# A change to a kernel

A Trainium2 kernel in Tile. Each change is traced through the code before it is run; then its result is given, and at the end why.

## The inputs

From the reference program:

~~~python
D_MODEL = 1024
BATCH = 1
SEQ = 256
DEPTH = 2
D_FF = 2816
EPS = 1e-6
NSA_HEADS = 8
NSA_KV_GROUPS = 2
HEAD_DIM = 64
NSA_WIDTH = NSA_HEADS * HEAD_DIM
KV_WIDTH = NSA_KV_GROUPS * HEAD_DIM
CMP_BLOCK = 32
CMP_STRIDE = 16
CMP_HIDDEN = 128
SLC_BLOCK = 64
RATIO = SLC_BLOCK // CMP_STRIDE
SLC_TOP_N = 16
WINDOW = 512
Q_BLOCK = 128
FORCE_BONUS = 1e4
CONV_WIDTH = 512
CONV_K = 3
IN_SIZES = (NSA_WIDTH, 3 * NSA_HEADS, KV_WIDTH, KV_WIDTH, KV_WIDTH, KV_WIDTH,
            KV_WIDTH, KV_WIDTH, CONV_WIDTH, CONV_WIDTH, CONV_WIDTH)
IN_COLS = sum(IN_SIZES)
IN_SPLITS = tuple(int(s) for s in np.cumsum(IN_SIZES)[:-1])
MIX_OUT = NSA_WIDTH + CONV_WIDTH
RWKV_HEAD = 64
RWKV_HEADS = D_MODEL // RWKV_HEAD
DECAY_LORA = 64
AAA_LORA = 64
GATE_LORA = 128
LNX_EPS = 64e-5
kernel_name = "hybrid_nsa_shortconv_rwkv7_macaron"
~~~

The reference program's inputs, by name, type and shape:

~~~text
x: float32 [1, 256, 1024]
l0_ffn1_pre_g: float32 [1024]
l0_ffn1_post_g: float32 [1024]
l0_ffn1_w_gate: float32 [1024, 2816]
l0_ffn1_w_up: float32 [1024, 2816]
l0_ffn1_w_down: float32 [2816, 1024]
l0_mix_pre_g: float32 [1024]
l0_mix_post_g: float32 [1024]
l0_w_in: float32 [1024, 2840]
l0_cmp_pe_k: float32 [32, 64]
l0_cmp_w1_k: float32 [2048, 128]
l0_cmp_w2_k: float32 [128, 64]
l0_cmp_pe_v: float32 [32, 64]
l0_cmp_w1_v: float32 [2048, 128]
l0_cmp_w2_v: float32 [128, 64]
l0_conv_w: float32 [3, 512]
l0_conv_b: float32 [512]
l0_w_out: float32 [1024, 1024]
l0_ffn2_pre_g: float32 [1024]
l0_ffn2_post_g: float32 [1024]
l0_ffn2_w_gate: float32 [1024, 2816]
l0_ffn2_w_up: float32 [1024, 2816]
l0_ffn2_w_down: float32 [2816, 1024]
l1_ffn1_pre_g: float32 [1024]
l1_ffn1_post_g: float32 [1024]
l1_ffn1_w_gate: float32 [1024, 2816]
l1_ffn1_w_up: float32 [1024, 2816]
l1_ffn1_w_down: float32 [2816, 1024]
l1_mix_pre_g: float32 [1024]
l1_mix_post_g: float32 [1024]
l1_mu: float32 [6, 1024]
l1_w_r: float32 [1024, 1024]
l1_w_k: float32 [1024, 1024]
l1_w_v: float32 [1024, 1024]
l1_w_o: float32 [1024, 1024]
l1_w0: float32 [1024]
l1_w_dec1: float32 [1024, 64]
l1_w_dec2: float32 [64, 1024]
l1_a0: float32 [1024]
l1_w_a1: float32 [1024, 64]
l1_w_a2: float32 [64, 1024]
l1_w_g1: float32 [1024, 128]
l1_w_g2: float32 [128, 1024]
l1_k_k: float32 [1024]
l1_k_a: float32 [1024]
l1_r_k: float32 [16, 64]
l1_lnx_g: float32 [1024]
l1_lnx_b: float32 [1024]
l1_ffn2_pre_g: float32 [1024]
l1_ffn2_post_g: float32 [1024]
l1_ffn2_w_gate: float32 [1024, 2816]
l1_ffn2_w_up: float32 [1024, 2816]
l1_ffn2_w_down: float32 [2816, 1024]
~~~

## The kernel

This version passes the check below. Parts that the changes do not touch are left out, as marked.

~~~python
from contextlib import ExitStack, contextmanager
from math import prod
import concourse.bass as bass
import concourse.tile as tile
from concourse import mybir
from concourse.masks import make_identity
F32 = mybir.dt.float32
F32R = mybir.dt.float32r
AF = mybir.ActivationFunctionType
ALU = mybir.AluOpType
AX = mybir.AxisListType.X
PSUM = bass.MemoryType.PSUM
P = 128
D = 1024
S = 256
KD = D // P
FF = 2816
KF = FF // P
EPS = 1e-6
KAPPA = 0.6065306597126334
def row_bcast(ap, n):
    return bass.AP(tensor=ap.tensor, offset=ap.offset, ap=[[0, P], [1, n]])
class Trunk:
    PIN = 15
    LAST = 4
    LEAD = (0, 4)
    SHQ = 2
    SH0 = 2
    PROJ = "fccfccccfcccmmfcmcfmmffcfcmfmfcmffcfffccmmmmffccc"
    ATT = "ffafaffafaffaaaafffaafffaafaaafaaafaafffaaafafafaffaffafffaafafafaafffaaafaaaafffffaffaafa"
    RE = 1
    VPIN = 5
    HSV = (0, 2, 3, 4, 7)
    HPIN = 1
    PRE = 14
    CA = 6
    CB = 11
    FILL = "vvvz-vvtvvvbvvvhth-vvvvtthvtvtvv-h-vv-h-"
    TAIL = ("vvvgvz0xxvxx0A00gAggsB0eA000aAy1a1y1a1aa1yBy11b1bb2B22b2B2b222ocpocc33cc33p3d/3dooddodqooo"
            "ooooooq")
    WIDE = (1, 3)
    MA = ()
    HP = ((1, 0),)
    def __init__(self, tc, A, es):
        self.tc, self.nc, self.A = tc, tc.nc, A
        pool = lambda name, bufs, **kw: es.enter_context(tc.tile_pool(name=name, bufs=bufs, **kw))
        self.const = pool("const", 1)
        self.nlo = 0
        self.lead = None
        self.raws = pool("raws", 4)
        self.up = pool("up", 18)
        self.bp = pool("bp", 8)
        self.xp = pool("xp", 4)
        self.small = pool("small", 1)
        self.gains = pool("gains", 2)
        self.ps_mm = pool("ps_mm", 4, space=PSUM)
        self.ps_fl = pool("ps_fl", 2, space=PSUM)
        self.ps_tr = pool("ps_tr", 2, space=PSUM)
        self.ident = self.const.tile([P, P], F32, name="ident")
        make_identity(self.nc, self.ident)
        self.nhalf = self.const.tile([P, 1], F32, name="nhalf")
        self.nc.vector.memset(self.nhalf, -0.5)
        self.x = [self.const.tile([P, D], F32, name=f"x{m}") for m in range(2)]
    def bank(self):
        return self.ps_mm.tile([P, 512], F32, name="mm")
    def fbank(self):
        return self.ps_fl.tile([P, 512], F32, name="fl")
    def tbank(self):
        return self.ps_tr.tile([P, 512], F32, name="tr")
    def u(self, dt=F32):
        return self.up.tile([P, 1024], dt, name="u")
    def b8(self, dt=F32):
        return self.bp.tile([P, 2048], dt, name="b8")
    def b8k(self, dt=F32):
        return self.b8(dt)[:, :2048].rearrange("p (k s) -> p k s", s=S)
    def xn(self):
        return self.xp.tile([P, 1024], F32, name="xn")
    def sm(self, name, *shape, bufs=1):
        return self.small.tile([P] + list(shape), F32, name=name, bufs=bufs)
    def behind(self, engine):
        traced = self.nc.cur_bb.bb.instructions
        return self.tc.issue_after(next(i for i in reversed(traced) if i.engine == engine))
    @contextmanager
    def pe_after(self, ins):
        traced = self.nc.cur_bb.bb.instructions
        n = len(traced)
        yield
        for i in traced[n:]:
            if i.engine == mybir.EngineType.PE:
                self.tc.add_manual_dep(i, ins.ins.name, mybir.DependencyInfo(
                    mybir.DependencyClass.Sync, mybir.DependencyReason.DATA))
    @contextmanager
    def pe_in_order(self):
        traced = self.nc.cur_bb.bb.instructions
        n = len(traced)
        yield
        prev = None
        for i in traced[n:]:
            if i.engine == mybir.EngineType.PE:
                if prev is not None:
                    self.tc.add_manual_dep(i, prev.name, mybir.DependencyInfo(
                        mybir.DependencyClass.NoSync, mybir.DependencyReason.DATA))
                prev = i
    def paced(self, main, fill):
        for ins in main:
            step = object()
            with self.pe_after(ins) if ins is not None else ExitStack():
                step = next(fill, step)
    def packed(self):
        t = self.small.tile([P, 1296], F32, name="pk")
        used = [0]
        def piece(*shape):
            o, n = used[0], prod(shape)
            used[0] += n
            assert used[0] <= 1296
            ap = t[:, o:o + n]
            return ap if len(shape) == 1 else ap.rearrange({2: "p (a b) -> p a b", 3: "p (a b c) -> p a b c"}[len(shape)],
                                                           **dict(zip("ab", shape)))
        return piece
    def load_x(self, m):
        for sl in self.HALF:
            self.nc.sync.dma_start(self.x[m][:, sl], self.A["x"][0, m * P:(m + 1) * P, sl])
    def store_x(self, m):
        if m < 0:
            return
        for sl in self.HALF:
            self.nc.sync.dma_start(self.A["out"][0, m * P:(m + 1) * P, sl], self.x[m][:, sl])
    def gain_cols(self, name):
        nc = self.nc
        row, col, pt = self.xn()[0:KD, 0:P], self.sm("gcol", KD), self.tbank()
        nc.sync.dma_start(row, self.A[name].rearrange("(k p) -> k p", p=P))
        nc.tensor.transpose(pt[:, :KD], row, self.ident[0:KD, 0:KD])
        nc.vector.tensor_copy(col, pt[:, :KD])
        return col
    def hl_tiles(self):
        return [self.b8(F32R).rearrange("p (k i s) -> p k i s", k=4, i=2) for _ in range(2)]
    def hl(self, t, k, s=slice(0, S)):
        return tuple(t[k // 4][:, k % 4, i, s] for i in range(2))
    def norm_in(self, gname):
        hilo = []
        def start(m, first=False):
            if m < 0:
                hilo.extend([(self.gain_cols if first else self.gain)(gname), *self.hl_tiles()])
                return
            g, *hl = hilo
            if g.shape[1] == KD:
                self.hT_split(self.pre_norm(m), hl, m, g)
            else:
                self.hT_split(self.pre_norm(m, g), hl, m)
        return hilo, start
    def gain(self, name):
        t = self.gains.tile([P, D], F32, name="gain")
        self.nc.sync.dma_start(t, row_bcast(self.A[name], D))
        return t
    def kview(self, name):
        return self.A[name].rearrange("(k p) f -> p k f", p=P)
    def split(self, src, hi, lo):
        self.nc.scalar.activation(hi, src, AF.Copy)
        return self.nc.vector.tensor_sub(lo, src, hi.bitcast(F32))
    def split_u(self, src):
        n = src.shape[1]
        hi, lo = (self.u(F32R)[:, :n * src.shape[2]].rearrange("p (a b) -> p a b", a=n) for _ in range(2))
        self.nlo += 1
        if n == 1 and src.shape[2] == 512:
            if self.nlo % 3 == 0:
                self.nc.vector.tensor_copy(hi, src)
                self.nc.gpsimd.tensor_sub(lo, src, hi.bitcast(F32))
            else:
                self.split(src, hi, lo)
            return hi, lo
        pool = self.share and self.nlo % self.share == 0
        self.nc.scalar.activation(hi, src, AF.Copy)
        ax = 1 if n > 1 else 2
        m = src.shape[ax] // (2 if pool else 1)
        for i in range(0, src.shape[ax], m):
            c = (slice(None),) * ax + (slice(i, i + m),)
            (self.nc.gpsimd if pool else self.nc.vector).tensor_sub(lo[c], src[c], hi[c].bitcast(F32))
        return hi, lo
    def load_w(self, src, nk, pieces, transfers=1):
        raw = self.raws.tile([P, nk, src.shape[2]], F32, name="raw")
        n = nk // transfers
        for i in range(0, nk, n):
            self.nc.sync.dma_start(raw[:, i:i + n, :], src[:, i:i + n, :])
        n = nk // pieces
        out = []
        for i in range(pieces):
            hi, lo = self.split_u(raw[:, i * n:(i + 1) * n, :])
            out += [(hi[:, k, :], lo[:, k, :]) for k in range(n)]
        return out
    def cols(self, src, spans):
        raw = self.raws.tile([P, KD, sum(w for _, w in spans)], F32, name="raw")
        o = 0
        for c, w in spans:
            self.nc.sync.dma_start(raw[:, :, o:o + w], src[:, :, c:c + w])
            o += w
        return raw
    def split_cols(self, raw, c0, n):
        nk = min(KD, 1024 // n)
        out = []
        for k0 in range(0, KD, nk):
            hi, lo = self.split_u(raw[:, k0:k0 + nk, c0:c0 + n])
            out += [(hi[:, k, :], lo[:, k, :]) for k in range(nk)]
        return out
    def mm3(self, out, a, b, start, stop):
        mm = self.nc.tensor.matmul
        mm(out, a[0], b[0], start=start, stop=False)
        mm(out, a[0], b[1], start=False, stop=False)
        mm(out, a[1], b[0], start=False, stop=stop)
    def rstd(self, ss, eps):
        nc = self.nc
        r, r2 = self.sm("rstd", 1, bufs=8), self.sm("rstd2", 1, bufs=8)
        nc.vector.scalar_tensor_tensor(r, ss[0], eps, ss[1], op0=ALU.add, op1=ALU.add)
        nc.gpsimd.tensor_tensor(r2, r, self.nhalf, op=ALU.pow)
        return r2
    HALF = (slice(0, 512), slice(512, 1024))
    def pre_norm(self, m, g=None):
        nc = self.nc
        xn, xg = self.xn(), self.x[m] if g is None else self.xn()
        ss = []
        for sl in self.HALF:
            ss.append(self.sm("ss", 1, bufs=8))
            nc.scalar.activation(xn[:, sl], self.x[m][:, sl], AF.Square, scale=1.0 / 32, accum_out=ss[-1])
            if g is not None:
                (nc.vector if m else nc.gpsimd).tensor_tensor(xg[:, sl], self.x[m][:, sl], g[:, sl], op=ALU.mult)
        r = self.rstd(ss, EPS)
        for sl in self.HALF:
            nc.vector.tensor_scalar(xn[:, sl], xg[:, sl], r, None, op0=ALU.mult)
        return xn
    def transposed(self, src, n):
        pt = self.tbank()
        for j in range(n):
            t = self.nc.tensor.transpose(pt[:, j * P:(j + 1) * P], src[:, j * P:(j + 1) * P], self.ident)
        self.last_tr = t.ins
        return pt[:, :n * P].rearrange("p (a b) -> p a b", b=P)
    def hT_split(self, xn, t, m, g=None):
        for h in range(2):
            pt = self.transposed(xn[:, h * 512:(h + 1) * 512], 4)
            hi, lo = (t[h][:, :, i, m * P:(m + 1) * P] for i in range(2))
            if g is None:
                self.split(pt, hi, lo)
                continue
            for i in range(4):
                k = h * 4 + i
                self.nc.scalar.activation(hi[:, i], pt[:, i, :], AF.Copy, scale=g[:, k:k + 1])
                self.nc.vector.scalar_tensor_tensor(lo[:, i], pt[:, i, :], g[:, k:k + 1], hi[:, i].bitcast(F32),
                                                    op0=ALU.mult, op1=ALU.subtract)
    def post_norm(self, m, g, half):
        nc = self.nc
        c = 0.5 if half else 1.0
        t, sq, ss = self.xn(), self.xn(), []
        def take(b):
            sl = self.HALF[len(ss)]
            ss.append(self.sm("ss", 1, bufs=8))
            nc.scalar.activation(sq[:, sl], b, AF.Square, scale=1.0 / (32 * c), accum_out=ss[-1])
            r = self.rstd(ss, EPS / (c * c)) if len(ss) == 2 else None
            nc.vector.tensor_mul(t[:, sl], b, g[:, sl])
            if r is not None:
                for sl in self.HALF:
                    nc.vector.scalar_tensor_tensor(self.x[m][:, sl], t[:, sl], r, self.x[m][:, sl],
                                                   op0=ALU.mult, op1=ALU.add)
        return take
    def out_proj(self, w, a, order, split, gname, half, after, by_k=False):
        ws = {}
        gpost = self.gain(gname)
        after(-1)
        yb = {}
        def fetch(i):
            if i < len(order) and order[i] not in ws:
                ws[order[i]], ws[order[i + 1]] = self.load_w(w(order[i]), 2, 2)
        def step(i, m, hh):
            k = order[i]
            fetch(i)
            b = ws[k][0][:, hh * 512:(hh + 1) * 512], ws[k][1][:, hh * 512:(hh + 1) * 512]
            if (m, hh) not in yb:
                yb[m, hh] = self.bank() if m else self.fbank()
            self.mm3(yb[m, hh], a(k, m), b, i == 0, i == len(order) - 1)
        for i in range(split):
            for m in range(2):
                for hh in range(2):
                    step(i, m, hh)
            yield
        tail = range(split, len(order))
        take = self.post_norm(0, gpost, half)
        steps = [(i, hh) for hh in range(2) for i in tail]
        if by_k:
            steps.sort()
            for i in (0, 2):
                fetch(i)
                yield
        for i, hh in steps:
            if by_k and i % 2 == 0:
                fetch(i + 4)
            step(i, 0, hh)
            if i == len(order) - 1:
                take(yb[0, hh])
            yield
        self.last_tr = None
        after(0)
        take = self.post_norm(1, gpost, half)
        n = len(order) - self.LAST
        steps = [(i, hh) for i in range(split, n) for hh in range(2)]
        steps += [(i, hh) for hh in range(2) for i in range(n, len(order))]
        with ExitStack() as es:
            for j, (i, hh) in enumerate(steps):
                if j == self.PIN and self.last_tr is not None:
                    es.enter_context(self.tc.issue_after(self.last_tr))
                step(i, 1, hh)
                if i == len(order) - 1 and hh == 0:
                    take(yb[1, 0])
                if j % 2:
# ... lines 311 to 314 left out
    def ffn(self, p):
        hilo, start = self.norm_in(p + "_pre_g")
        return start, lambda after: self.ffn_body(p, hilo[1:], after)
    def mm_wide(self, b, w, t):
        mm = self.nc.tensor.matmul
        for k in range(KD):
            x = t[k // 4][:, k % 4]
            b2 = b.rearrange("p (i s) -> p i s", i=2)
            if k < KD - 1:
                mm(b2, w[k][0], x, start=k == 0, stop=False)
                mm(b2[:, 0], w[k][1], x[:, 0], start=False, stop=False)
            else:
                mm(b2[:, 0], w[k][1], x[:, 0], start=False, stop=False)
                mm(b2, w[k][0], x, start=False, stop=True)
    def ffn_body(self, p, ht, after):
# ... lines 330 to 332 left out
        at = []
        def h(k, m):
            return self.hl(ht, k, slice(m * P, (m + 1) * P))
        def a(k, m):
            return tuple(t[:, k % 8, m * P:(m + 1) * P] for t in at[k // 8])
        at.append((self.b8k(F32R), self.b8k(F32R)))
        ws = [[], []]
        for j, src in enumerate((wg, wu)):
            for k in range(0, KD, 4):
                q = 4 if self.lead else 1
                ws[j] += self.load_w(src[:, k:k + 4, 0:512], 4, 2 * min(q, 2), q)
                if self.lead and (j, k) == self.LEAD:
                    self.lead()
                    self.lead = None
        for m in range(2):
# ... lines 348 to 353 left out
            nc.scalar.activation(sg, bg, AF.Silu)
            nc.vector.tensor_mul(aa, bu, sg)
            hi, lo = (t[:, 0:4, m * P:(m + 1) * P] for t in at[0])
            self.split(self.transposed(aa, 4), hi, lo)
        for kb in range(4, KF, 2):
            if kb % 8 == 0:
                at.append((self.b8k(F32R), self.b8k(F32R)))
            raws = [self.cols(src, [(kb * P, 2 * P)]) for src in (wg, wu)]
            t = self.xn()
            sg, aa = t[:, :512], t[:, 512:]
            for i in range(2):
                for raw, bank, dst in ((raws[0], self.fbank, sg), (raws[1], self.bank, aa)):
                    b, dst = bank(), dst[:, i * S:(i + 1) * S]
                    self.mm_wide(b, self.split_cols(raw, i * P, P), ht)
                    nc.scalar.activation(dst, b[:, S:], AF.Copy)
                    nc.vector.tensor_add(dst, b[:, :S], dst)
            nc.scalar.activation(sg, sg, AF.Silu)
            nc.vector.tensor_mul(aa, aa, sg)
            hi, lo = (t[:, kb % 8:kb % 8 + 2, :] for t in at[kb // 8])
            self.split(aa.rearrange("p (a b) -> p a b", b=S), hi, lo)
        for _ in self.out_proj(lambda k: wd[:, k:k + 2, :], a, list(range(KF)), 14, p + "_post_g", True, after):
            pass
    def l0_mix(self):
        hilo, start = self.norm_in("l0_mix_pre_g")
        return start, lambda after: self.l0_body(hilo[1:], after)
    def l0_body(self, ht, after):
        nc, A = self.nc, self.A
        self.share = self.SHQ
        V, T, G, SC = nc.vector, nc.tensor, nc.gpsimd, nc.scalar
        ident = self.ident
        H, NB = 8, 32
        BIG = 1e30
# ... lines 386 to 389 left out
        def h(k, m):
            return self.hl(ht, k, slice(m * P, (m + 1) * P))
        def hh(k):
            return self.hl(ht, k)
        def gather(b, pairs):
            for k, (x, y) in enumerate(pairs):
                self.mm3(b, x, y, k == 0, k == KD - 1)
                if k % 2 and k < KD - 1:
                    yield
        pk1 = self.b8()[:, :1536]
# ... lines 400 to 415 left out
        raw, vw = self.cols(win, [(920, P), (1176, P)]), []
        rawg = self.cols(win, [(512, 24)])
        for k0 in range(0, KD, 3):
            n = min(3, KD - k0)
            hi, lo = (self.u(F32R)[:, :n * 280].rearrange("p (a b) -> p a b", a=n) for _ in range(2))
            for src, c in ((raw, slice(0, 256)), (rawg, slice(256, 280))):
                self.split(src[:, k0:k0 + n, :], hi[:, :, c], lo[:, :, c])
            vw += [(hi[:, k, :], lo[:, k, :]) for k in range(n)]
        def queries(m):
            b = self.fbank()
            yield from gather(b, [(h(k, m), qw[k]) for k in range(KD)])
            q = self.xn()[:, :512]
            SC.activation(q.rearrange("p (r g d) -> p r g d", g=2, r=4), b.rearrange("p (g r d) -> p r g d", g=2, r=4),
                          AF.Copy, scale=0.125)
            yield
            t = (slice(None), slice(None), slice(m * P, (m + 1) * P))
            V.tensor_copy(qT[t], self.transposed(q, 4))
            SC.activation(qhl[0][t], qT[t], AF.Copy)
            G.tensor_sub(qhl[1][t], qT[t], qhl[0][t].bitcast(F32))
            yield
        def vals(m):
            b = self.fbank()
            yield from gather(b[:, :280], [(h(k, m), vw[k]) for k in range(KD)])
            SC.activation(val[m], b[:, :256].rearrange("p (a b) -> p a b", b=P), AF.Copy)
            e = pk(3, H)
            SC.activation(e, b[:, 256:280].rearrange("p (a b) -> p b a", b=3), AF.Copy)
            eg.append(e)
            yield
        def keys():
# ... lines 445 to 453 left out
            for e in eg:
                SC.activation(e, e, AF.Exp, scale=-1.0)
                G.tensor_scalar(e, e, 1.0, None, op0=ALU.add)
            yield
        def masks():
            bias.append(self.b8()[:, :2048].rearrange("p (h s) -> p h s", h=H))
            dm = self.xn()
            dist, madd = dm[:, 0:S], dm[:, S:2 * S]
            G.iota(dist, pattern=[[-1, S]], base=P, channel_multiplier=1, allow_small_or_imprecise_dtypes=True)
            V.tensor_scalar(madd, dist, 0.0, None, op0=ALU.is_ge)
            V.tensor_scalar(madd, madd, BIG, -BIG, op0=ALU.mult, op1=ALU.add)
            for i in range(H):
                V.scalar_tensor_tensor(bias[0][:, i, :], dist, -slopes[i], madd, op0=ALU.mult, op1=ALU.add)
                yield
            G.iota(cdist, pattern=[[P, 2], [-16, NB]], base=-31, channel_multiplier=1,
                   allow_small_or_imprecise_dtypes=True)
            V.tensor_scalar(cval, cdist, 0.0, None, op0=ALU.is_ge)
            V.tensor_scalar(cadd, cval, BIG, -BIG, op0=ALU.mult, op1=ALU.add)
            for i in range(H):
                V.scalar_tensor_tensor(cbias[:, :, i, :], cdist, -slopes[i], cadd, op0=ALU.mult, op1=ALU.add)
            yield
        def features():
            raw = self.cols(win, [(536, 256)])
            w = [self.split_cols(raw, i * P, P) for i in range(2)]
            for n in "kv":
                w1[n] = self.raws.tile([P, 16, P], F32, name="raw")
# ... lines 480 to 510 left out
        def compress():
            ga, hb = {}, {}
            for n in "kv":
                hb[n] = self.bank()
                for j in range(16):
                    T.matmul(hb[n][:, :33], w1[n][:, j, :], kd[n][:, j:j + 8 * 32 + 1:8], start=j == 0, stop=j == 15)
                    if j % 4 == 3 and j < 15:
                        yield
                pc = pk(1)
                V.tensor_copy(pc, hb[n][:, 32:33])
                t = pk(2, 2, 15)
                u, u2 = t[:, 0], t[:, 1]
                V.tensor_scalar(u, hb[n][:, :32].rearrange("p (a b) -> p a b", b=16)[:, :, :15], pc, None, op0=ALU.add)
                V.tensor_mul(u2, u, u)
                V.tensor_scalar(u2, u2, 0.044715, 1.0, op0=ALU.mult, op1=ALU.add)
                V.tensor_mul(u2, u2, u)
                SC.activation(u2, u2, AF.Tanh, scale=0.7978845608028654)
                ga[n] = pk(2, NB)
                G.memset(ga[n], 0.0)
                V.tensor_scalar(u2, u2, 1.0, 0.5, op0=ALU.add, op1=ALU.mult)
                V.tensor_mul(ga[n][:, :, :15], u2, u)
                yield
# ... lines 533 to 550 left out
        def combine(m, i, ob):
            V.tensor_mul(cf[m][:, i, :], sums[m][:, i, :], eg[m][:, i, :])
            V.reciprocal(cf[m][:, i, :], cf[m][:, i, :])
            first = oa[m] is None
            if first:
                oa[m] = self.u().rearrange("p (w h d) -> p w h d", w=2, d=64)
            dst = oa[m][:, 0 if first else 1]
            V.tensor_mul(dst, ob.rearrange("p (a b) -> p a b", b=64), cf[m][:, i, :, None].to_broadcast([P, H, 64]))
            if not first:
                V.tensor_add(oa[m][:, 0], oa[m][:, 0], dst)
        def attend(m):
            L = (m + 1) * P
# ... lines 563 to 565 left out
            else:
                todo = [[(br, h0 + r) for r in range(2) for br in range(2)] for h0 in range(0, H, 2)]
            nm = [self.sm("nm", H, bufs=4) for _ in range(2)]
            def scores(pieces):
                b = self.bank()
# ... lines 571 to 577 left out
                for i, (br, h) in enumerate(pieces):
                    V.tensor_tensor_reduce(s[:, i * L:(i + 1) * L], b[:, i * L:(i + 1) * L], bias[0][:, h, S - L:],
                                           1.0, -3.0e38, ALU.add, ALU.max, nm[br][:, h:h + 1])
                h0, h1 = pieces[0][1], pieces[-1][1] + 1
                for br in sorted({br for br, _ in pieces}):
                    V.tensor_scalar(nm[br][:, h0:h1], nm[br][:, h0:h1], -1.0, None, op0=ALU.mult)
                for i, (br, h) in enumerate(pieces):
                    SC.activation(s[:, i * L:(i + 1) * L], s[:, i * L:(i + 1) * L], AF.Exp, bias=nm[br][:, h:h + 1],
                                  accum_out=sums[m][:, 1 + br, h:h + 1])
                return s, pT
            def turn(s, pT):
                SC.activation(pT.rearrange("p (a b) -> p a b", b=P), self.transposed(s, 4), AF.Copy)
            def apply(pieces, pT):
                for i, (br, h) in enumerate(pieces):
                    if br not in o:
                        o[br] = self.bank()
                    g = h // 4
                    for c in range(m + 1):
                        j = i * (m + 1) + c
                        T.matmul(o[br][:, h * 64:(h + 1) * 64], pT[:, j * P:(j + 1) * P],
                                 val[c][:, br, g * 64:(g + 1) * 64], start=c == 0, stop=c == m)
                    if h + 1 == H:
                        combine(m, 1 + br, o[br])
            n, sp = len(todo), {}
            for i in range(n + 2):
                if i < n:
# ... lines 604 to 611 left out
        def attend_cmp(m):
# ... lines 613 to 617 left out
            for g in range(2):
                V.tensor_add(sc[:, g * 4:g * 4 + 4, :], b[:, :H * NB].rearrange("p (r g n) -> p g r n", g=2, n=NB)[:, g],
                             cbias[:, m, g * 4:g * 4 + 4, :])
            mx = self.sm("cmx", H, bufs=2)
            V.tensor_reduce(mx, sc, axis=AX, op=ALU.max)
            V.tensor_sub(sc, sc, mx[:, :, None].to_broadcast([P, H, NB]))
            SC.activation(sc, sc, AF.Exp)
            V.tensor_mul(sc, sc, cval[:, m:m + 1, :].to_broadcast([P, H, NB]))
            V.tensor_reduce(sums[m][:, 0, :], sc, axis=AX, op=ALU.add)
            V.tensor_scalar(sums[m][:, 0, :], sums[m][:, 0, :], 1e-30, None, op0=ALU.max)
            yield
# ... lines 629 to 638 left out
        def finish(m):
            s = (slice(None), slice(0, 4), slice(m * P, (m + 1) * P))
            self.split(self.transposed(oa[m][:, 0].rearrange("p a b -> p (a b)"), 4), mhi[s], mlo[s])
            yield
        def conv():
            for i0 in range(0, 4, 2):
                raws = [self.cols(win, [(1304 + s * 512 + i0 * P, 256)]) for s in (1, 2, 0)]
                for i in range(i0, i0 + 2):
# ... lines 647 to 649 left out
                    for j in range(3):
# ... lines 651 to 655 left out
                        elif j == 1:
                            V.tensor_mul(z[:, 2:], b, cc)
                            SC.activation(y, z[:, 2:], AF.Identity, scale=ccol[:, i, 2:3], bias=ccol[:, i, 3:4])
                            V.scalar_tensor_tensor(y, z[:, 1:S + 1], ccol[:, i, 1:2], y, op0=ALU.mult, op1=ALU.add)
                            V.scalar_tensor_tensor(y, z[:, 0:S], ccol[:, i, 0:1], y, op0=ALU.mult, op1=ALU.add)
                        else:
                            V.tensor_mul(y, b, y)
                            self.split(y, mhi[:, 4 + i, :], mlo[:, 4 + i, :])
                        yield
        def a(k, m):
            return mhi[:, k, m * P:(m + 1) * P], mlo[:, k, m * P:(m + 1) * P]
        def seq(*gens):
            for g in gens:
                yield from g
        w1, w2, bias = {}, {}, []
        for _ in seq(queries(0), vals(0)):
            pass
# ... lines 673 to 691 left out
    def l1_mix(self):
        st = {}
        def start(m):
            if m < 0:
                self.l1_setup(st)
            else:
                self.l1_start(st, m)
        return start, lambda after: self.l1_body(st, after)
    def l1_setup(self, st):
        nc, A = self.nc, self.A
        V, T, G = nc.vector, nc.tensor, nc.gpsimd
# ... lines 703 to 715 left out
        V.tensor_scalar(cols[:, :, 14:15], cols[:, :, 9:10], 0.5, None, op0=ALU.mult)
        V.tensor_scalar(cols[:, :, 15:16], cols[:, :, 9:10], -0.5, 1.0, op0=ALU.mult, op1=ALU.add)
        lw1 = self.raws.tile([P, 2, KD, P], F32, name="raw")
        st["da"], st["mda"] = lw1[:, 0], lw1[:, 1]
# ... lines 720 to 726 left out
    def l1_mixin(self, st, out, i, k, t0, n):
        self.nc.vector.scalar_tensor_tensor(out, st["xx"][:, k, t0:t0 + n], st["cols"][:, k, i:i + 1],
                                            st["hT"][:, k, t0:t0 + n], op0=ALU.mult, op1=ALU.add)
    def l1_vraw(self, st, hh, i):
        raw = st["vraw"][hh, i] = self.raws.tile([P, 4, 512], F32, name="raw")
        self.nc.sync.dma_start(raw, self.kview("l1_w_v")[:, i * 4:i * 4 + 4, hh * 512:(hh + 1) * 512])
    def l1_start(self, st, m):
        V, SC = self.nc.vector, self.nc.scalar
# ... lines 735 to 739 left out
        xn = self.pre_norm(m, st["g"])
# ... lines 741 to 750 left out
    def l1_xv(self, st, m):
        for k in range(KD):
            self.l1_mixin(st, st["xv"][:, k, m * P:(m + 1) * P], 3, k, m * P, P)
    def l1_body(self, st, after):
# ... lines 755 to 757 left out
        V, T, G, SC = nc.vector, nc.tensor, nc.gpsimd, nc.scalar
        ident = self.ident
        NC, CH, C = 8, 4, 64
# ... lines 761 to 776 left out
        sel = self.small.tile([P, NC, 16], F32R, name="sel")
# ... lines 778 to 784 left out
        def lora_da(m):
            b = self.bank()[:, :P]
            s = slice(m * P, (m + 1) * P)
            for k in range(KD):
                T.matmul(b, st["da"][:, k, :], hT[:, k, s], start=k == 0, stop=False)
            for k in range(KD):
                T.matmul(b, st["mda"][:, k, :], xx[:, k, s], start=False, stop=k == KD - 1)
            SC.activation(hid[lo, s], b[lo], AF.Tanh)
            SC.activation(hid[hi, s], b[hi], AF.Copy)
        VT, ZV = [], []
        def values(hh, m):
            if len(VT) == hh:
                VT.append(self.gains.tile([P, 2, 512], F32, name="gain"))
            b = self.bank()
            for k in range(KD):
                if k % 4 == 0 and (hh, k // 4) not in st["vraw"]:
                    self.l1_vraw(st, hh, k // 4)
                T.matmul(b, st["xv"][:, k, m * P:(m + 1) * P], st["vraw"][hh, k // 4][:, k % 4, :],
                         start=k == 0, stop=k == KD - 1)
                yield
            b3, v3 = (t.rearrange("p (h d) -> p h d", d=64) for t in (b, VT[hh][:, m, :]))
            vm = vmean[:, m, hh * 8:hh * 8 + 8]
            z3 = lambda j: ZV[m][hi, j, hh * 8:hh * 8 + 8, :]
            bc = lambda j: vm[half[j], :, None].to_broadcast([64, 8, 64])
            if hh * m:
                SC.activation(VT[hh][:, m, :], b, AF.Copy)
                V.tensor_reduce(vm, b3, axis=AX, op=ALU.add)
                V.tensor_scalar(vm, vm, -1.0 / 64, None, op0=ALU.mult)
                for j in range(2):
                    V.tensor_add(z3(j), v3[half[j]], bc(j))
                yield
                return
            for h in range(8):
                SC.activation(v3[:, h], b3[:, h], AF.Copy, accum_out=vm[:, h:h + 1])
            SC.activation(vm, vm, AF.Copy, scale=-1.0 / 64)
            for j in range(2):
                if hh + m:
                    for h in range(8):
                        SC.activation(z3(j)[:, h], v3[half[j], h], AF.Identity, bias=vm[half[j], h:h + 1])
                else:
                    G.tensor_tensor(z3(j), v3[half[j]], bc(j), op=ALU.add)
            yield
        def run(*gens):
            for g in gens:
                for _ in g:
                    pass
        kr_ = [self.b8()[:, :2048].rearrange("p (c j s) -> p c j s", c=4, j=CH) for _ in range(2)]
        def zv_tile():
            ZV.append(self.b8()[:, :2048].rearrange("p (j h d) -> p j h d", j=2, h=16))
            G.memset(ZV[-1][lo], 0.0)
        zv_tile()
        BK = lambda c: gk[c // 4][:, c % 4]
        KR = lambda c: kr_[c // 4][:, c % 4]
        lora_da(0)
        v = values(0, 0)
        for i in range(KD + 1):
            with self.tc.issue_after(self.last_tr) if i >= self.VPIN and self.last_tr is not None else ExitStack():
                next(v, None)
        lora_da(1)
# ... lines 844 to 846 left out
        raw = self.cols(wr, [(0, 2 * P)])
# ... lines 848 to 852 left out
        lw2 = self.raws.tile([P, 2, 1024], F32, name="raw")
# ... lines 854 to 857 left out
        def mixed(i):
            for hh in range(2):
                t = self.xn().rearrange("p (a b) -> p a b", b=S)
                for j in range(4):
                    self.l1_mixin(st, t[:, j, :], i, hh * 4 + j, 0, S)
                yield t
        def xsplit(i):
            out = []
            for t in mixed(i):
                h_, l_ = self.split_u(t)
                out += [(h_[:, j, :], l_[:, j, :]) for j in range(4)]
            return out
        def sblock(ws, x):
            b = self.bank()
            for k in range(KD):
                self.mm3(b[:, :S], ws[k], x[k], k == 0, k == KD - 1)
            return b[:, :S]
        xr = xsplit(0)
        xg = self.b8k()
        def mixes():
            for k in range(KD):
# ... lines 879 to 886 left out
            for k in range(KD):
                self.l1_mixin(st, st["xv"][:, k, P:], 3, k, P, P)
                self.l1_mixin(st, xg[:, k, :], 5, k, 0, S)
                if k % 2:
                    yield
        xk, mx_ = [], mixes()
        for c in range(NC):
            b = sblock(rw.pop(c), xr)
            SC.activation(KR(c)[:, :, 64:128], m4(b), AF.Copy)
            for n in range(c + 1, min(c + 1 + self.RE, NC)):
                if n not in rw:
                    if n % 2 == 0:
                        raw = self.cols(wr, [(n * P, 2 * P)])
                    rw[n] = self.split_cols(raw, (n % 2) * P, P)
            with self.behind(mybir.EngineType.DVE):
                next(mx_, None)
                if c > 3:
# ... lines 904 to 909 left out
        dt = self.gains.tile([P, 1024], F32, name="gain")
        dt4 = dt.rearrange("p (t j h) -> p t j h", j=2, h=16)
        AM = []
        def kstep(c, kw):
# ... lines 914 to 920 left out
            for ps, dst, o in ((lo, cz4[:, :, 1:], W0), (hi, m4(ta), A0)):
                b = self.fbank()
                T.matmul(b[:, :S], lw2[ps, 0, cs], hid[ps, :], start=True, stop=True)
                SC.activation(dst, m4(b[:, :S]), AF.Tanh, scale=0.5, bias=col(o))
            G.memset(cz4[:, :, 0:1], 0.0)
            G.tensor_scalar(cz4[:, :, 1:], cz4[:, :, 1:], 0.5, 0.5, op0=ALU.mult, op1=ALU.add)
            V.tensor_tensor_scan(cz, rst, cz, 0.0, ALU.mult, ALU.add)
            SC.activation(m4(ep), cz4[:, :, 1:], AF.Exp, scale=KAPPA)
            SC.activation(cz, cz, AF.Exp, scale=-KAPPA)
            G.tensor_scalar(ff[:, c, :], cz4[:, :, 64], 1.0, None, op0=ALU.mult)
            G.tensor_scalar(ku, ta, col(KA), col(KB), op0=ALU.mult, op1=ALU.add)
            V.scalar_tensor_tensor(ta, ta, 1.0, ep, op0=ALU.add, op1=ALU.mult)
            b = sblock(kw, xk)
            SC.activation(kr, b, AF.Copy, scale=col(KK))
            SC.activation(sp[:, :S], b, AF.Square, scale=col(KK))
            V.tensor_mul(ku, b, ku)
            kap, r = KR(c)[:, :, 0:64], KR(c)[:, :, 64:128]
# ... lines 938 to 944 left out
        def head_sums(c):
            for i in range(2):
                t = T.matmul(hs[0:16, :], sel[:, c, :], hsp[:, c % 2, i], start=c + i == 0, stop=c + i == NC)
            return t.ins
        def head_split(c, sp):
            for o in (0, S):
                h_, l_ = (hsp[:, c % 2, i, o:o + S] for i in range(2))
                SC.activation(h_, sp[:, o:o + S], AF.Copy)
                (V if c in self.HSV else G).tensor_sub(l_, sp[:, o:o + S], h_.bitcast(F32))
        def gram(c):
            t = self.u().rearrange("p (q j s) -> p q j s", q=2, j=CH)
            AM.append(t)
            b = [self.bank().rearrange("p (j s) -> p j s", j=CH) for _ in range(2)]
            for j in range(CH):
# ... lines 959 to 962 left out
            for g in range(2):
                for h_ in range(2):
                    s = slice(h_ * 32, h_ * 32 + 32)
                    d = slice(g * 64 + h_ * 32, g * 64 + h_ * 32 + 32)
                    for q in range(2):
                        src = t[s, q, 2 * g:2 * g + 2, s].rearrange("p j t -> p t j")
                        dst = dt4[d, :, :, 2 * c + q]
                        if q:
                            SC.activation(dst, src, AF.Copy)
                        else:
                            V.tensor_copy(dst, src)
        for c in range(NC):
            if c % 2 == 0:
# ... lines 976 to 996 left out
        def bonus():
            SC.activation(t16[0:16, S:], hs[0:16, S:], AF.Copy)
            for g in range(2):
                SC.activation(rn[lo, 2 * g:2 * g + 2, :], rnc[half[g]].rearrange("p (j h) -> p j h", j=2), AF.Copy)
            b = self.bank()
            for m in range(2):
                T.transpose(b[:, m * 16:m * 16 + 16], t16[0:16, S + m * P:S + (m + 1) * P], ident[0:16, 0:16])
            SC.activation(bon, b[:, 0:32].rearrange("p (m h) -> p m h", m=2), AF.Copy)
            yield
        XT, X1 = [], []
        def base():
            li, xi = self.xn(), self.xn()
            SC.activation(xi, ones.to_broadcast([P, 1024]), AF.Copy, scale=0.0)
            V.memset(xi[:, 0:1024:33], 1.0)
            V.transpose(li, dt)
# ... lines 1012 to 1018 left out
            for j in range(31):
# ... lines 1020 to 1024 left out
                for e, _, row, col, t in act:
                    e.tensor_tensor(t, col, row, op=ALU.mult)
                ins = [e.tensor_tensor(x, x, t, op=ALU.subtract) for e, x, _, _, t in act]
                yield ins[0]
            xt, xs = self.u(), self.u()
            V.transpose(xs.rearrange("p (j h) -> p j h", h=32), xi.rearrange("p (i j) -> p j i", j=32))
# ... lines 1031 to 1034 left out
        def spread(g):
            xs, xt = xc
            x1 = xs
            if g:
                x1 = self.xn()
                SC.activation(x1[0:32, :], xs[64:96, :], AF.Copy)
            X1.append(x1[0:32, :].rearrange("p (j h) -> p h j", h=32))
            SC.activation(XT[g][0:32, :, 0:32], xt[g * 64:g * 64 + 32], AF.Copy)
            return V.tensor_copy(XT[g][32:64, :, 32:64], xt[g * 64 + 32:g * 64 + 64])
        def x64(g):
            mid = slice(32, 64)
            tt = self.xn()[mid].rearrange("p (j h s) -> p j h s", j=2, s=32)
            for j in range(2):
                b = self.tbank()[mid].rearrange("p (h s) -> p h s", s=32)
                for h in range(16):
                    T.matmul(b[:, h, :], AM[h // 2][0:32, h % 2, 2 * g + j, 32:64], X1[g][:, j * 16 + h, :],
                             start=True, stop=True)
                ins = V.tensor_mul(tt[:, j], b, rn[mid, 2 * g + j, :, None].to_broadcast([32, 16, 32]))
                yield ins
            for j in range(2):
                b = self.tbank()[0:32].rearrange("p (h s) -> p h s", s=32)
# ... lines 1056 to 1058 left out
                if g:
                    SC.activation(dst, b, AF.Copy, scale=-1.0)
                else:
                    V.tensor_scalar(dst, b, -1.0, None, op0=ALU.mult)
                yield
        tok = []
        def tokens():
            for j in range(CH - 1):
                t = self.u().rearrange("p (c d) -> p c d", c=NC)
                tok.append(t)
                for hf in range(2):
                    b = self.tbank().rearrange("p (c d) -> p c d", c=4)
                    for i in range(4):
                        T.transpose(b[:, i, :], BK(hf * 4 + i)[:, j, :], ident)
                    SC.activation(t[:, hf * 4:hf * 4 + 4, :], b, AF.Copy)
                    yield
        LG, QG, lnx = {}, {}, []
        def gate_in():
            b = self.bank()[:, :S]
            for k in range(KD):
                T.matmul(b, g1[:, k, :], xg[:, k, :], start=k == 0, stop=k == KD - 1)
                if k % 2:
                    yield
            SC.activation(hg, b, AF.Tanh, scale=0.5)
            G.tensor_scalar(hg, hg, 0.5, 0.5, op0=ALU.mult, op1=ALU.add)
            yield
        def gates():
            for m in range(2):
                LG[m] = self.u()
                for hh in range(2):
                    b = self.fbank()
                    sl = slice(hh * 512, (hh + 1) * 512)
                    T.matmul(b, hg[:, m * P:(m + 1) * P], wg2[:, sl], start=True, stop=True)
                    if hh:
                        SC.activation(LG[m][:, sl], b, AF.Copy)
                    else:
                        V.tensor_copy(LG[m][:, sl], b)
                    yield
        def affine(m):
            if not lnx:
                lnx.append(self.raws.tile([P, 2, 1024], F32, name="raw"))
# ... lines 1100 to 1103 left out
            for hh in range(2):
                sl = slice(hh * 512, (hh + 1) * 512)
                G.tensor_tensor(qg[:, sl].rearrange("p (h d) -> p h d", d=64),
                                VT[hh][:, m, :].rearrange("p (h d) -> p h d", d=64),
                                bon[:, m, hh * 8:hh * 8 + 8, None].to_broadcast([P, 8, 64]), op=ALU.mult)
                G.tensor_tensor(qg[:, sl], qg[:, sl], lnx[0][:, 1, sl], op=ALU.add)
                yield
                G.tensor_tensor(qg[:, sl], qg[:, sl], lg[:, sl], op=ALU.mult)
                G.tensor_tensor(lg[:, sl], lg[:, sl], lnx[0][:, 0, sl], op=ALU.mult)
                yield
        state = self.u().rearrange("p (q c i) -> p q c i", q=2, c=NC)
        for q in range(2):
            G.memset(state[half[1 - q], q], 0.0)
        YB = {}
        def chain(j):
# ... lines 1119 to 1129 left out
            for h in range(2):
                for c in range(4 * h, 4 * h + 4):
                    for q in range(2):
                        T.matmul(kb[h][lo, c % 4, q, :], AM[c][:, q, j, 0:64], zv(c, q),
                                 start=not j and c % 4 + q == 0, stop=c % 4 + q == 4)
                V.scalar_tensor_tensor(u4[lo, ch[h]], kb[h][lo], -1.0,
                                       rn[lo, j, hd[h], None].to_broadcast([64, 8, 64]).rearrange("p (c q) i -> p c q i", q=2),
# ... lines 1137 to 1165 left out
            for h in range(2):
                for c in range(4 * h, 4 * h + 4):
                    for q in range(2):
                        T.matmul(kb[h][hi, c % 4, q, :], AM[c][:, q, j, 64:128], zv(c, q),
                                 start=not j and c % 4 + q == 0, stop=c % 4 + q == 4)
                yield
        mx, ys = [], {}
        def chunk_norm(j):
            m, jj = j // 2, j % 2
            if m not in ys:
                ys[m] = self.xn()
            var, rs = self.sm("var", 16, bufs=2), self.sm("rs", 16, bufs=2)
            for h in range(2):
                if j in self.WIDE:
                    y2 = ys[m][hi, h * 512:h * 512 + 512]
                    SC.activation(y2.rearrange("p (c q i) -> p c q i", c=4, q=2), YB[j][h][hi], AF.Square, scale=0.125)
                    V.tensor_reduce(var[hi, h * 8:h * 8 + 8], y2.rearrange("p (n i) -> p n i", i=64), axis=AX, op=ALU.add)
                    yield
                    continue
                for n in range(8):
                    SC.activation(ys[m][hi, n * 64:n * 64 + 64], YB[j][h][hi, n // 2, n % 2, :], AF.Square, scale=0.125,
                                  accum_out=var[hi, h * 8 + n:h * 8 + n + 1])
                yield
            v, r, t = var[hi], rs[hi], self.sm("root", 16, bufs=2)[hi]
            V.tensor_scalar(v, v, 64e-5, None, op0=ALU.add)
            SC.activation(t, v, AF.Sqrt)
            V.reciprocal(r, t)
            V.tensor_mul(t, r, r)
            V.scalar_tensor_tensor(t, t, -0.5, v, op0=ALU.mult, op1=ALU.mult)
            V.scalar_tensor_tensor(r, t, 1.5, r, op0=ALU.add, op1=ALU.mult)
            yield
            for h in range(2):
                hd = slice(8 * h, 8 * h + 8)
                if (j, h) in self.MA:
                    for n in range(8):
                        SC.activation(ys[m][half[jj], h * 512 + n * 64:h * 512 + n * 64 + 64], YB[j][h][hi, n // 2, n % 2, :],
                                      AF.Copy, scale=rs[hi, h * 8 + n:h * 8 + n + 1])
                    yield
                    continue
# ... lines 1205 to 1208 left out
        def head_out(m):
            y = ys[m]
            for h in range(2):
                sl = slice(h * 512, h * 512 + 512)
                e = G if (m, h) in self.HP else V
                e.tensor_tensor(y[:, sl], y[:, sl], LG[m][:, sl], op=ALU.mult)
                e.tensor_tensor(y[:, sl], y[:, sl], QG[m][:, sl], op=ALU.add)
            yield
            self.hT_split(y, mx, m)
            yield
        def seq(*gens):
            for g in gens:
                yield from g
        def a(k, m):
            return self.hl(mx, k, slice(m * P, (m + 1) * P))
        def zeros():
            for _ in range(2):
                XT.append(self.b8()[:, :2048].rearrange("p (h t) -> p h t", t=64))
                SC.activation(XT[-1][32:64, :, 0:32], ones[32:64, :, None].to_broadcast([32, 32, 32]), AF.Copy, scale=0.0)
                yield
        parts = dict(b=bonus(), t=tokens(), v=seq(values(0, 1), values(1, 0), values(1, 1)), h=gate_in(), z=zeros(), g=gates())
        def fill():
            for p in self.FILL:
                if p in parts:
                    next(parts[p])
                yield
# ... lines 1235 to 1241 left out
        def late(g, first=0):
            E = mybir.EngineType
            for _ in range(first):
                next(g)
                yield
            for _ in iter(int, 1):
                with self.behind(E.DVE), self.behind(E.Activation), self.behind(E.Pool):
                    if next(g, g) is g:
                        return
                yield
        def spread1():
            spread(1)
            SC.activation(self.sm("root", 16, bufs=2)[:, 0:1], ones, AF.Sqrt)
            yield
# ... lines 1256 to 1259 left out
        parts |= dict(x=x64(0), y=x64(1), s=late(spread1()), e=late(parts["v"]), p=late(head_out(0)), q=head_out(1),
                      A=late(affine(0)), B=late(affine(1)), o=late(out))
# ... lines 1262 to 1278 left out
        def lead():
            t.load_x(1)
            start(1)
# ... lines 1282 to 1284 left out
_INS = ['x', 'l0_ffn1_pre_g', 'l0_ffn1_post_g', 'l0_ffn1_w_gate', 'l0_ffn1_w_up', 'l0_ffn1_w_down', 'l0_mix_pre_g', 'l0_mix_post_g', 'l0_w_in', 'l0_cmp_pe_k', 'l0_cmp_w1_k', 'l0_cmp_w2_k', 'l0_cmp_pe_v', 'l0_cmp_w1_v', 'l0_cmp_w2_v', 'l0_conv_w', 'l0_conv_b', 'l0_w_out', 'l0_ffn2_pre_g', 'l0_ffn2_post_g', 'l0_ffn2_w_gate', 'l0_ffn2_w_up', 'l0_ffn2_w_down', 'l1_ffn1_pre_g', 'l1_ffn1_post_g', 'l1_ffn1_w_gate', 'l1_ffn1_w_up', 'l1_ffn1_w_down', 'l1_mix_pre_g', 'l1_mix_post_g', 'l1_mu', 'l1_w_r', 'l1_w_k', 'l1_w_v', 'l1_w_o', 'l1_w0', 'l1_w_dec1', 'l1_w_dec2', 'l1_a0', 'l1_w_a1', 'l1_w_a2', 'l1_w_g1', 'l1_w_g2', 'l1_k_k', 'l1_k_a', 'l1_r_k', 'l1_lnx_g', 'l1_lnx_b', 'l1_ffn2_pre_g', 'l1_ffn2_post_g', 'l1_ffn2_w_gate', 'l1_ffn2_w_up', 'l1_ffn2_w_down']
_STAGES = [("ffn", "l0_ffn1"), ("l0_mix",), ("ffn", "l0_ffn2"),
           ("ffn", "l1_ffn1"), ("l1_mix",), ("ffn", "l1_ffn2")]
def kernel(**inputs):
# ... lines 1289 to 1293 left out
    for name in _INS:
        a = _np.ascontiguousarray(inputs[name])
        arrays[f"in_{name}_dram"] = a
        aps[name] = nc.dram_tensor(f"in_{name}_dram", a.shape, mybir.dt.from_np(a.dtype), kind="ExternalInput").ap()
    aps["out"] = nc.dram_tensor("out_0_dram", (1, S, D), F32, kind="ExternalOutput").ap()
# ... lines 1299 to 1303 left out
~~~

## The check

Each version is built for the chip and then run in the instruction-level simulator with its race detector on. The run must end, and the outputs must be finite and agree with the reference within bounds. A version can fail by a data race, a semaphore race, a deadlock, NaN or inf, wrong values, a read of memory that it has not written, or a refusal by the build. The simulator fills memory that was never written with NaN and refuses most reads of bytes that still belong to an earlier tile. Tile gives a tile its slot at its first write; tiles of one tag take their slots in the order in which the code first writes them, while other ready work may be reordered; a deadlock over slots is found when the kernel is built.

## Change 1, to the kernel above

~~~diff
--- before.py
+++ after.py
@@ -60,6 +60,11 @@
         make_identity(self.nc, self.ident)
         self.nhalf = self.const.tile([P, 1], F32, name="nhalf")
         self.nc.vector.memset(self.nhalf, -0.5)
+        self.epsc = {}
+        for e in (EPS, EPS / (0.5 * 0.5)):
+            self.epsc[e] = self.const.tile([P, 1], F32, name="eps")
+            self.nc.vector.memset(self.epsc[e], e)
+        self.tail_of, self.held, self.free = {}, [], 0
         self.x = [self.const.tile([P, D], F32, name=f"x{m}") for m in range(2)]
     def bank(self):
         return self.ps_mm.tile([P, 512], F32, name="mm")
@@ -158,6 +163,12 @@
         self.nc.scalar.activation(hi, src, AF.Copy)
         return self.nc.vector.tensor_sub(lo, src, hi.bitcast(F32))
     def split_u(self, src):
+        self.free -= 1
+        with ExitStack() as es:
+            for i in self.held if self.free < 0 else ():
+                es.enter_context(self.tc.issue_after(i))
+            return self.split_free(src)
+    def split_free(self, src):
         n = src.shape[1]
         hi, lo = (self.u(F32R)[:, :n * src.shape[2]].rearrange("p (a b) -> p a b", a=n) for _ in range(2))
         self.nlo += 1
@@ -206,23 +217,33 @@
         mm(out, a[0], b[0], start=start, stop=False)
         mm(out, a[0], b[1], start=False, stop=False)
         mm(out, a[1], b[0], start=False, stop=stop)
-    def rstd(self, ss, eps):
+    def rstd(self, ss):
         nc = self.nc
         r, r2 = self.sm("rstd", 1, bufs=8), self.sm("rstd2", 1, bufs=8)
-        nc.vector.scalar_tensor_tensor(r, ss[0], eps, ss[1], op0=ALU.add, op1=ALU.add)
-        nc.gpsimd.tensor_tensor(r2, r, self.nhalf, op=ALU.pow)
+        nc.scalar.activation(r, ss[1], AF.Identity, bias=ss[0])
+        self.tail_of["pow"] = nc.gpsimd.tensor_tensor(r2, r, self.nhalf, op=ALU.pow).ins
         return r2
+    def sum_in(self, ss, sq, src, scale, eps):
+        s = self.sm("ss", 1, bufs=8)
+        i = self.nc.scalar.activation(sq, src, AF.Square, scale=scale, accum_out=s)
+        if not ss:
+            e = self.sm("sse", 1, bufs=8)
+            self.nc.scalar.activation(e, s, AF.Identity, bias=self.epsc[eps])
+            s = e
+        ss.append(s)
+        return i
     HALF = (slice(0, 512), slice(512, 1024))
     def pre_norm(self, m, g=None):
         nc = self.nc
         xn, xg = self.xn(), self.x[m] if g is None else self.xn()
         ss = []
         for sl in self.HALF:
-            ss.append(self.sm("ss", 1, bufs=8))
-            nc.scalar.activation(xn[:, sl], self.x[m][:, sl], AF.Square, scale=1.0 / 32, accum_out=ss[-1])
+            self.tail_of["sq"] = self.sum_in(ss, xn[:, sl], self.x[m][:, sl], 1.0 / 32, EPS).ins
             if g is not None:
-                (nc.vector if m else nc.gpsimd).tensor_tensor(xg[:, sl], self.x[m][:, sl], g[:, sl], op=ALU.mult)
-        r = self.rstd(ss, EPS)
+                self.tail_of["xg"] = nc.vector.tensor_tensor(xg[:, sl], self.x[m][:, sl], g[:, sl], op=ALU.mult).ins
+        r = self.rstd(ss)
+        if m == 0 and g is not None:
+            self.held, self.free = list(self.tail_of.values()), 4
         for sl in self.HALF:
             nc.vector.tensor_scalar(xn[:, sl], xg[:, sl], r, None, op0=ALU.mult)
         return xn
@@ -250,9 +271,8 @@
         t, sq, ss = self.xn(), self.xn(), []
         def take(b):
             sl = self.HALF[len(ss)]
-            ss.append(self.sm("ss", 1, bufs=8))
-            nc.scalar.activation(sq[:, sl], b, AF.Square, scale=1.0 / (32 * c), accum_out=ss[-1])
-            r = self.rstd(ss, EPS / (c * c)) if len(ss) == 2 else None
+            self.sum_in(ss, sq[:, sl], b, 1.0 / (32 * c), EPS / (c * c))
+            r = self.rstd(ss) if len(ss) == 2 else None
             nc.vector.tensor_mul(t[:, sl], b, g[:, sl])
             if r is not None:
                 for sl in self.HALF:
~~~

### Trace

1. The diff, hunk by hunk.
 - `__init__`: two [P, 1] F32 tiles from `self.const`, both `name="eps"`, each memset on VectorE; also `tail_of`, `held`, `free`.
 - `split_u`: counts `free` down, opens `issue_after` on each held instruction once `free` is negative, then calls `split_free`, the old body.
 - `rstd`: loses `eps`; the VectorE sum becomes a ScalarE Identity with `bias=ss[0]`; the pow is recorded in `tail_of`.
 - `sum_in`: new; Square with accumulator, and for the first half a ScalarE Identity into a new tag `sse` (bufs 8) with bias `self.epsc[eps]`.
 - `pre_norm`: uses `sum_in`; the gain product is always on VectorE; `held` and `free = 4` are set for m == 0 with a gain.
 - `post_norm`: uses `sum_in` with `EPS / (c * c)`.

2. The arithmetic of the sum. Before, `scalar_tensor_tensor(r, ss[0], eps, ss[1], op0=ALU.add, op1=ALU.add)` gave ss0 + eps + ss1. Now `e = s + epsc[eps]` replaces the first entry, and `activation(r, ss[1], AF.Identity, bias=ss[0])` gives ss1 + (ss0 + eps). In `sum_in`, `if not ss:` is tested before `ss.append(s)`, so eps enters on the first half only. With the second half, `ss` has one element and the raw sum is appended. The value is the same up to rounding.

3. Do the dictionary keys match? Keys are `EPS` = 1e-6 and `EPS / (0.5 * 0.5)`. `pre_norm` passes `EPS`. `post_norm` passes `EPS / (c * c)` with c = 0.5 or 1.0: 0.5 * 0.5 is the same float expression, and 1e-6 / 1.0 is exactly 1e-6. No KeyError occurs, and `post_norm`'s index `self.HALF[len(ss)]` is taken before `sum_in` appends, so halves 0 and 1 are chosen as before.

4. Operand legality. The biases `ss[0]` and `epsc[eps]` are [P, 1] SBUF F32 columns; the Trainium skill's page "ScalarE: Activation LUTs" states that bias may be a per-partition pointer operand. In `post_norm` the Square still reads PSUM on ScalarE, as it did. The moved gain product reads and writes SBUF on VectorE, with both inputs starting at partition 0. GpSimd touches only `r`, `nhalf` and `r2`, all in SBUF. These are closed.

5. The same-engine read after write: the accumulator `s` is written by ScalarE and read by the next ScalarE Identity. This hazard needs a semaphore, and the tiles are tracked by Tile's dependency hook, which sets it; none of these lines sit in a critical block.

6. Slots for `ss` and `sse`. Each norm takes two `ss` and one `sse`, with 8 slots each. For m = 0 and then m = 1 that is four `ss` and two `sse`. A raw `ss` of half 0 now dies at the Identity, earlier than before. `rstd` reads `ss[1]` and the `sse` tile at once. No lifetime here crosses eight later allocations of its tag in the printed callers.

7. The edges of `held`. `held` holds the last instruction for "sq", "xg" and "pow" at `pre_norm(0, g)`; engines ScalarE, VectorE and GpSimd. Trips: with `free = 4`, the first `split_u` gives 3, then 2, 1, 0, all free; the fifth gives -1 and opens three `issue_after` contexts. Before any such norm, `free` starts at 0 and the first call gives -1, but `held` is empty, so no context opens. Every held instruction was traced before the split that waits on it, so each edge points backward in program order. Could a slot still turn it into a cycle? The held norm needs the x tile and `xn` slots, which were asked for earlier in the code than the later splits. Nothing printed shows those slots depending on a later split. That part stays a low risk.

8. The two `eps` tiles. The loop runs `for e in (EPS, EPS / (0.5 * 0.5))` and both trips call `self.const.tile([P, 1], F32, name="eps")`. The pool is `self.const = pool("const", 1)`, so one slot per tag. Does the name set the tag? `sm` passes `name=name, bufs=bufs`, and two `nm` tiles come from one comprehension with `bufs=4`; `u()` rotates 18 slots under the single name "u"; the x tiles in this same pool carry distinct names `f"x{m}"`. All of these show that tiles of equal name share slots. So both trips land on tag "eps" with one slot.

9. Lifetimes on that slot. Trip 1: tile A (1e-6) gets the slot at its memset. Trip 2: tile B (4e-6) needs the slot at its memset, so it waits until A is released. A's release depends on all of A's accessors. Those are the Identity in each `pre_norm` (`..., 1.0 / 32, EPS`) and each `post_norm` with c = 1. Names rebound in Python do not end A: `self.epsc[EPS]` stays in the dictionary and is read up to the last stage's `pre_norm`.

10. Who needs B? `ffn_body` calls `out_proj(..., p + "_post_g", True, after)`, so `half` is True and `post_norm` passes key 4e-6. In the first stage, `l0_ffn1`, `take` on half 0 emits the Identity with `bias=self.epsc[4e-6]`, which must follow B's memset. Its result goes through `rstd` into the update of `self.x[m]`.

11. Does that update precede a read of A? The next stage's norm runs `pre_norm` on that updated x: the Square reads `self.x[m]`, and then the Identity on its accumulator reads A. `l0_mix`, the later feed-forwards and `l1_mix` all do so. The chain is: B's memset waits for A's release; A's release waits for the `pre_norm` of `l0_mix`; that waits for x from `l0_ffn1`; that waits for the Identity on B; that waits for B's memset. The loop closes.

12. Could another order escape it? Writing B before A is not possible, since tiles of one tag are first written in code order. A's readers cannot be finished first, since x ties them to B. Reordering of other ready work does not break the data dependences. No left-out line is in this chain: `out_proj`, `sum_in` and `norm_in` show it, and the elided part of `kernel` only has to run the `_STAGES` in order.

13. Weighing. Steps 2 to 7 leave no certain fault; the `held` edges are only a low risk. Steps 8 to 12 give a cycle over one slot that holds on every schedule, and it is met while the kernel is being built. The forecast is that scheduling finds the second `eps` memset waiting for ever, and the version fails as a deadlock before any simulation of values.

Verdict before the run: it deadlocks (chance of passing: 4 in 100).

### Result

The version deadlocked.

~~~text
DeadlockException: Deadlock detected!
Tile eps_94 (needed by I-95, InstMemset from kernel.py::66) is waiting for a slot of tag 'eps' (without tag= or offset=, a tile's tag is its name) of pool 'const' (bufs=1); all of that tag's slots are held by eps_92.
Tile gain_3014 (needed by I-3015, InstDMACopy from kernel.py::158) is waiting for a slot of tag 'gain' (without tag= or offset=, a tile's tag is its name) of pool 'gains' (bufs=2); all of that tag's slots are held by gain_1299, gain_1301.
Tile raw_2220 (needed by I-2221, InstDMACopy from kernel.py::205) is waiting for a slot of tag 'raw' (without tag= or offset=, a tile's tag is its name) of pool 'raws' (bufs=4); all of that tag's slots are held by raw_1900, raw_1911, raw_1913, raw_2088.
If the tiles on a line above must be live at the same time, raise bufs= for their tag or give some of them another tag.
  line 1319, in kernel: with tile.TileContext(nc, schedule_with_timeline_sim=True) as tc:
~~~

## Trying a fix

Steps 8 to 12 found this fault: eps_94 is the second trip's tile, needed by the memset I-95, and eps_92 is the first trip's, holding the one slot of tag 'eps' in pool 'const' (bufs=1). One repair is to give the two constants separate slots, since both must be live together.

~~~diff
--- before.py
+++ after.py
@@ -63,5 +63,5 @@
         self.epsc = {}
         for e in (EPS, EPS / (0.5 * 0.5)):
-            self.epsc[e] = self.const.tile([P, 1], F32, name="eps")
+            self.epsc[e] = self.const.tile([P, 1], F32, name=f"eps{len(self.epsc)}")
             self.nc.vector.memset(self.epsc[e], e)
         self.tail_of, self.held, self.free = {}, [], 0
~~~

The first trip names its tile eps0 and the second eps1, because the dictionary grows by one entry between them, so neither memset waits for the other. The gain and raw lines of the message wait downstream of that memset and should go with it. The new slot costs one small padded column. What remains is the risk of the held edges, or of a full SBUF, hidden until now; both look small beside the cured cycle. Chance of passing: 85 in 100.

The patched version passed the check.

The run confirms that with two names the kernel builds and agrees with the reference; it was not run on a chip. The patch cures the fault and adds no order. It gives up one further small slot in `const` and no part of the change. The waits on gain and raw went with it, as forecast. No other printed place shows the slip. The `held` edges and the moved gain product were not tested alone.

## Why change 1 failed

The deciding rule is that, without `tag=` or `offset=`, a tile's tag is its name, and that tiles of one tag share its slots; it comes from the message and the pool's description. Two tiles of one tag that has one slot cannot be live together; `const` gives each tag one slot, and the call passes no `bufs=` of its own, as `sm("nm", H, bufs=4)` does. Before the change eps was an immediate of `scalar_tensor_tensor` on VectorE, so no tile held it, and `nhalf` was a single tile under its own name.

On a chip. The build stops while the instructions are being ordered, so no program exists and nothing reaches a chip.

The trace in hindsight. Steps 8 to 11 decided it, and they hold. Step 9's "each `post_norm` with c = 1" rests on `out_proj` calls for the mix stages that are left out, and step 12 assumes that the elided part of `kernel` runs `_STAGES` in order; the chain through `pre_norm` needs only the second. The doubt left open in step 7, the `held` edges, is settled for the check: the patched version keeps them and passes. The waits on gain and raw were not foreseen by the trace; they were the stall spreading, since they went when only the name was changed.

To carry over. When a change allocates several tiles under one name, in a loop or not, count how many must be live at once against the slots of that tag; without `tag=` or `offset=`, a tile's tag is its name, and the slots are the pool's `bufs` unless the call gives its own. With one slot, check whether the first tile is still read after the second is needed.
